# A change to a kernel

A Trainium2 kernel in Tile. Each change is traced through the code before it is run; then its result is given, and at the end why.

## The inputs

From the reference program:

~~~python
D_MODEL = 1024
BATCH = 1
SEQ = 256
DEPTH = 2
CHUNK = 64
HEAD_DIM = 128
MIX_WIDTH = D_MODEL
RET_WIDTH = MIX_WIDTH // 2
SB_WIDTH = MIX_WIDTH - RET_WIDTH
N_RET_HEADS = RET_WIDTH // HEAD_DIM
N_SB_HEADS = SB_WIDTH // HEAD_DIM
D_FF = ((8 * D_MODEL // 3 + 255) // 256) * 256
SB_BLOCK = 128
ROPE_BASE = 10000.0
EPS = 1e-6
IN_WIDTHS = (RET_WIDTH, RET_WIDTH, RET_WIDTH, RET_WIDTH, SB_WIDTH, SB_WIDTH, SB_WIDTH)
IN_WIDTH = sum(IN_WIDTHS)
IN_SPLITS = tuple(int(c) for c in np.cumsum(IN_WIDTHS)[:-1])
GRID_W = 64
CTX_LEN = 256
N_MOD = 9
D_FF_2 = int(math.ceil(8 * D_MODEL / 3 / 128)) * 128
FFN_RES = 0.5
NEG_INF = -1e30
A_WIDTH = D_MODEL // 4
A_HEADS = 4
A_HEAD_DIM = A_WIDTH // A_HEADS
CHUNK_2 = 128
B_WIDTH = D_MODEL // 2
B_HEADS = 4
B_V_DIM = B_WIDTH // B_HEADS
B_QK_DIM = B_V_DIM // 2
C_WIDTH = D_MODEL // 4
C_HEAD_DIM = 64
C_HEADS = C_WIDTH // C_HEAD_DIM
C_KV_HEADS = 2
C_GROUP = C_HEADS // C_KV_HEADS
WINDOW = 128
BLK = 128
W_UV_A = 2 * A_WIDTH
def setup_inputs(seed=0):
    out = dict(first_inputs(seed))
    for name, value in second_inputs(seed + 1).items():
        if name != "x":
            out[name + "_2"] = value
    return out
def setup_inputs(seed=0):
    import zlib
    import numpy as np
    out = dict(_drawn_inputs(seed))
    spreads = {}
    factors = {'ret_norm_g': 5.776,
     'sb_norm_g': 3.325,
     'norm2_g': 3.087,
     'final_g': 2.813,
     'norm_pre_2': 4.546,
     'norm_post_2': 5.186,
     'gmlp_v_gain_2': 25.357,
     'gmlp_b_s_2': 73.425,
     'diff_subln_2': 200.0,
     'swa_sink_2': 8.0}
    for name, (base, spread) in spreads.items():
        noise = np.random.default_rng([zlib.crc32(name.encode()), seed]).standard_normal(out[name].shape)
        drawn = base * np.exp(spread * noise) if base else spread * noise
        out[name] = __import__('jax').numpy.asarray(drawn.astype(out[name].dtype))
    for name, factor in factors.items():
        out[name] = (out[name] * factor).astype(out[name].dtype)
    return out
~~~

## The kernel

This version passes the check below. Parts that the changes do not touch are left out, as marked.

~~~python
import math
from contextlib import ExitStack
import numpy as np
import concourse.bass as bass
import concourse.tile as tile
from concourse import mybir
from concourse._compat import with_exitstack
F32 = mybir.dt.float32
F32R = mybir.dt.float32r
I32 = mybir.dt.int32
AF = mybir.ActivationFunctionType
ALU = mybir.AluOpType
AX = mybir.AxisListType
PSUM = bass.MemoryType.PSUM
P = 128
D = 1024
S = 256
KT = D // P
DEPTH = 2
DFF = 2816
NJ = DFF // P
EPS = 1e-6
NMOD = 9
IN1 = 3584
GC = 256
GW = 1024
R_SLOTS = 5
# ... lines 28 to 42 stand in the diff
C_TRI = 0
C_VALID = 128
C_NEG = 256
C_ONED = 384
# ... lines 47 to 53 left out
TABLES = (("base", N_BASE), ("rope1", N_ROPE1), ("sb1", N_SB1), ("c2", N_C2), ("dec", N_DEC))
def const_tables():
    f = np.float32
    t = {n: np.zeros((P, w), f) for n, w in TABLES}
# ... lines 58 to 64 stand in the diff
    rope1[:64, C_COS1:C_COS1 + S] = rope1[64:, C_COS1:C_COS1 + S] = np.cos(ang)
    rope1[:64, C_SIN1:C_SIN1 + S] = np.sin(ang)
    rope1[64:, C_SIN1:C_SIN1 + S] = -np.sin(ang)
    i = np.arange(P)
# ... lines 69 to 101 left out
        self.start = None
        self.hl = None
class Unit:
# ... lines 105 to 111 stand in the diff
        super().__init__()
        self.name, self.prio = name, prio
    def add(self, pe, fn, grans=(), deps=()):
        u = Unit(pe, fn, tuple(grans), tuple(deps), self)
        for g in u.grans:
            g.left += 1
        self.append(u)
        return u
def plan(streams, r_slots):
    pos = {s: 0 for s in streams}
    t = 0.0
    order, grans = [], []
# ... lines 124 to 127 left out
    while any(pos[s] < len(s) for s in streams):
        best = None
        for s in streams:
# ... lines 131 to 144 left out
            for g in u.grans:
# ... lines 146 to 153 left out
                    n_new += 1
                    start = max(start, rdy)
                else:
# ... lines 157 to 163 stand in the diff
        _, s, u, start = best
        pos[s] += 1
        for g in u.grans:
            if g.idx is None:
                g.idx = len(grans)
# ... lines 169 to 187 left out
def tile_two_blocks(ctx: ExitStack, tc, io, out):
    nc = tc.nc
    V, A, PE, G = nc.vector, nc.scalar, nc.tensor, nc.gpsimd
    ctx.enter_context(tc.manual_schedule())
    cpool = ctx.enter_context(tc.tile_pool(name="cpool", bufs=1))
    raw_p = ctx.enter_context(tc.tile_pool(name="raw_p", bufs=RAW_SLOTS))
    hl_p = ctx.enter_context(tc.tile_pool(name="hl_p", bufs=R_SLOTS))
    wk = ctx.enter_context(tc.tile_pool(name="wk", bufs=1))
    sm = ctx.enter_context(tc.tile_pool(name="sm", bufs=4))
    ps_mm = ctx.enter_context(tc.tile_pool(name="ps_mm", bufs=8, space=PSUM))
# ... lines 198 to 219 stand in the diff
        return wk.tile(shape, F32, tag="t1k", name=name, bufs=4)
    def at_ps(shape, name):
        return ps_mm.tile(shape, F32, tag="mm", name=name)
    def mm_ps(shape, name):
        return ps_mm.tile(shape, F32, tag="mm", name=name)
    def st_ps(name):
        return ps_mm.tile([P, 512], F32, tag="mm", name=name)
    WIDTH = {"m": P, "k": GC, "row": 512}
    def wsl(g, part, k, c0, n):
        w = WIDTH[g.kind]
        return g.hl[:, part, k * w + c0:k * w + c0 + n]
    def mm3(ps, lh, ll, rh, rl, first, last):
        PE.matmul(ps, lh, rh, start=first, stop=False)
        PE.matmul(ps, lh, rl, start=False, stop=False)
        PE.matmul(ps, ll, rh, start=False, stop=last)
# ... lines 235 to 244 left out
    def rsqrt_small(v):
# ... lines 246 to 249 left out
        V.tensor_single_scalar(y.bitcast(I32), v.bitcast(I32), 1, op=ALU.logical_shift_right)
# ... lines 251 to 253 left out
        for _ in range(3):
# ... lines 255 to 263 left out
    def rstd_from(ps, n, inv):
        v = sm.tile([P, 16], F32, tag="rs_v", name="rs_v")[:, :n]
        V.tensor_scalar(v, ps, inv, EPS, op0=ALU.mult, op1=ALU.add)
        return rsqrt_small(v)
    def bcast(rb, y):
# ... lines 269 to 363 stand in the diff
                y = ytile[c]
                ps = mm_ps([P, 2, S], "mm_c")
                proj(ps[:, 0, :], gg[j], y)
                proj(ps[:, 1, :], gu[j], y)
                sg = t1k([P, S], "sg")
# ... lines 369 to 371 left out
                if j == 0:
                    abox["t"] = wk.tile([P, 4, 2, S], F32R, tag=f"B{c}", name=f"a{c}")
                hl = abox["t"][:, j % 4]
                A.copy(hl[:, 0, :], a)
# ... lines 376 to 386 stand in the diff
            if j >= 2 and j % 2 == 0:
                row(j // 2 - 1)
        return row(NJ // 2 - 1)
    def load_m(ap, n):
        return [Gran(ap[:, i * P:(i + 1) * P].rearrange("(k p) n -> p k n", p=P), "m") for i in range(n)]
    def load_k(ap, n):
        return [[Gran(ap[512 * e:512 * (e + 1), i * GC:(i + 1) * GC].rearrange("(k p) n -> p k n", p=P), "k")
                 for e in range(2)] for i in range(n)]
    def load_rows(ap, n):
        return [[Gran(ap[i * GC:(i + 1) * GC, 512 * e:512 * (e + 1)].rearrange("(k p) n -> p k n", p=P), "row")
                 for e in range(2)] for i in range(n)]
    def load_mix(ap, n, kcols):
        return [load_k(ap[:, i * GC:(i + 1) * GC], 1)[0] if i in kcols else load_m(ap[:, i * GC:(i + 1) * GC], 2)
                for i in range(n)]
# ... lines 401 to 425 stand in the diff
        rows = t2k([P, 4, P], "rows")
        r0, r1, r2, r3 = (rows[:, i, :] for i in range(4))
        def ld(r, at, src, n):
            G.dma_start(r[at:at + n, :], src)
# ... lines 430 to 441 left out
        lp = t2k([P, DEPTH, 4, 64], "lp")
        G.dma_start(lp.rearrange("p l i d -> p (l i d)"),
                    io["diff_lambda_2"].rearrange("l i d -> (l i d)").unsqueeze(0).to_broadcast([P, DEPTH * 256]))
        G.dma_start(sinkt.rearrange("p l h -> p (l h)"),
# ... lines 446 to 453 stand in the diff
        for r, (at, m) in zip(rows, n):
# ... lines 455 to 466 stand in the diff
        sl = sm.tile([P, DEPTH, 2], F32, tag="sl", name="sl", bufs=1)
        V.tensor_reduce(sl, pr, axis=AX.X, op=ALU.add)
        el = sm.tile([P, DEPTH, 2], F32, tag="el", name="el", bufs=1)
        A.activation(el, sl, AF.Exp)
        for l in range(DEPTH):
            li = 0.8 - 0.6 * math.exp(-0.3 * l)
            V.scalar_tensor_tensor(lamt[:, l:l + 1], el[:, l, 0:1], li, el[:, l, 1:2],
# ... lines 474 to 507 stand in the diff
                    post = vecs[:, V_POST + (l * 3 + j) * 8:V_POST + (l * 3 + j) * 8 + 8]
# ... lines 509 to 523 stand in the diff
        V.tensor_sub(o[:, 1, k:k + n, :], src, o[:, 0, k:k + n, :])
    def block1_layer(l, dep):
        gw = load_mix(io["w_in"][l], IN1 // GC, (4, 5, 12, 13))
        B = {}
        def alloc1():
            kq = wk.tile([P, 2, 4, S], F32, tag="k2", name="kq")
            vg = wk.tile([P, 2, 4 * S], F32, tag="v2", name="vg1")
            skq = wk.tile([P, 2, 4, S], F32, tag="A0", name="skq")
            svo = wk.tile([P, 2, 4 * S], F32, tag="A1", name="svo")
            B["rk"], B["rq"], B["sk"], B["sq"] = kq[:, 0], kq[:, 1], skq[:, 0], skq[:, 1]
            B["rv"] = vg[:, 0].rearrange("p (b n) -> p b n", b=2)
# ... lines 535 to 541 stand in the diff
            def fn():
                ps = mm_ps([P, 2, S], "mm_c")
                for m in range(2):
                    proj(ps[:, m, :], gw[gi][m], ytile[X])
# ... lines 546 to 548 left out
                dst = B[name][:, 2 * hb:2 * hb + 2, :]
                t2 = t2k([P, 2, S], "rt")
# ... lines 551 to 557 left out
        def plain(name, gi, scale):
            def fn():
                ps = mm_ps([P, 2, S], "mm_c")
                for m in range(2):
                    proj(ps[:, m, :], gw[gi][m], ytile[X])
                hb = gi % 2
                dst = B[name][:, 2 * hb:2 * hb + 2, :]
                if name == "rg":
                    A.activation(dst, ps, AF.Silu)
                elif scale != 1.0:
                    A.mul(dst, ps, scale)
                else:
                    A.copy(dst, ps)
            return fn
        def tokm(name, gi):
            def fn():
                ps = mm_ps([P, 2, GC], "mm_c")
                proj_t(ps, gw[gi], ytile[X])
                hb = gi % 2
                A.copy(B[name][:, :, hb * GC:(hb + 1) * GC], ps)
            return fn
        order = [(rope("rk", 2), 2, "rk0"), (rope("rq", 0), 0, "rq0"), (tokm("rv", 4), 4, "rv0"),
                 (rope("rk", 3), 3, "rk1"), (rope("rq", 1), 1, "rq1"), (tokm("rv", 5), 5, "rv1"),
                 (plain("sk", 10, 1.0), 10, "sk0"), (plain("sq", 8, 128 ** -0.5), 8, "sq0"),
                 (tokm("sv", 12), 12, "sv0"), (plain("sk", 11, 1.0), 11, "sk1"),
                 (plain("sq", 9, 128 ** -0.5), 9, "sq1"), (tokm("sv", 13), 13, "sv1"),
# ... lines 584 to 589 stand in the diff
            PE.matmul(ps[:, P:S], v[:, 1, h * P:(h + 1) * P], w[:, S:S + P], start=False, stop=True)
        def scores(ps, k, q, h):
            PE.matmul(ps[:, 0:S], k[:, h, 0:P], q[:, h, :], start=True, stop=True)
            PE.matmul(ps[:, S:S + P], k[:, h, P:S], q[:, h, P:S], start=True, stop=True)
# ... lines 594 to 615 left out
        def head_stats(src, name):
            def f():
                ps = st_ps("st_h")
                for h in range(4):
                    for b in range(2):
                        PE.matmul(ps[:, 2 * h + b:2 * h + b + 1], B[src][:, h, b * P:(b + 1) * P], onec[:, 0:1],
                                  start=True, stop=True)
                B[name] = rstd_from(ps[:, :8], 8, 1.0 / P)
            return f
        sbu = []
        for h in range(4):
# ... lines 627 to 633 stand in the diff
                A.activation(e, e, AF.Exp, scale=-1.0)
                A.activation(e, e, AF.Ln, bias=1.0)
                sp = t2k([P, 384], "sp")
# ... lines 637 to 660 left out
        def rapply():
            otile[X] = wk.tile([P, 2, KT, S], F32R, tag="y0", name="o0")
            for hb in range(2):
                rb = st_ps("st_rb")
# ... lines 665 to 673 left out
        def sapply():
            for hb in range(2):
                rb = st_ps("st_rb")
# ... lines 677 to 690 left out
        usa = sat.add(8 * MM4 / 2, sapply, deps=[(us, 1800.0)])
        go = load_rows(io["w_out"][l], 4)
        for i in range(4):
            dep = [(ura, 2500.0)] if i == 0 else ([(usa, 2500.0)] if i == 2 else ())
# ... lines 695 to 724 stand in the diff
        nk = 4 if c == X else 2
        n = nk * P
        n0 = nk - 2
        half = slice(S, 2 * S) if c == X else slice(0, S)
        ev = {}
# ... lines 730 to 748 left out
        def step(name, fn, g, deps=(), after=None):
# ... lines 750 to 766 left out
        def roped(name, gi, dst_of, scale, nop, deps=()):
            box = {}
            def fn():
                if name == "kb0":
                    alloc()
                ps = colps(gi)
                t = dst_of() if c == H else t2k([P, 2, S], "kr")
                if scale == 1.0:
                    A.copy(t, ps)
                else:
                    A.mul(t, ps, scale)
                box["t"] = t
# ... lines 779 to 782 left out
            def fn():
                ps = mm_ps([P, 2, GC], "mm_c")
                proj_t(ps, gw[7 + i], ytile[c])
                A.copy(K2["v"][:, n0:n0 + 2, i * GC:(i + 1) * GC], ps)
# ... lines 787 to 789 left out
            def fn():
                ps = colps(9)
                t = t2k([P, 2, S], "kcr")
                A.copy(t, ps)
                box["t"] = t
            def after():
                t = box["t"]
                ps = at_ps([P, 512], "at_t")
# ... lines 798 to 806 left out
            def fn():
                ps = mm_ps([P, 2, GC], "mm_c")
                proj_t(ps, gw[1], ytile[c])
                vf = B["gv"]
                A.activation(vf, ps, AF.Gelu_apprx_tanh)
                v = vf.rearrange("p b n -> p (b n)").rearrange("p (a d) -> p a d", d=64)
                q = t2k([P, 8, 64], "t2")
                V.tensor_mul(q, v, v)
                ss = sm.tile([P, 8], F32, tag="gss", name="gss", bufs=2)
                V.tensor_reduce(ss, q, axis=AX.X, op=ALU.add)
                r = rstd_from(ss, 8, 1.0 / 64)
                V.tensor_mul(v, v, r.unsqueeze(2).to_broadcast([P, 8, 64]))
                V.tensor_mul(vf, vf, K2["vg"].unsqueeze(1).to_broadcast([P, 2, GC]))
            step("v", fn, gw[1])
        def uvu():
            def fn():
                A.activation(B["gu"], colps(0), AF.Gelu_apprx_tanh)
# ... lines 824 to 832 left out
        if c == H or l == DEPTH - 1:
# ... lines 834 to 851 left out
            late.append(lambda: main.add(4 * MM, wst))
        uvv()
        roped("qb0", 2, lambda: B["q"][:, 0:2, :], 0.125, 1)
        uvu()
# ... lines 856 to 863 stand in the diff
                V.scalar_tensor_tensor(m, extra, -1.0, m, op0=ALU.mult, op1=ALU.min)
            s = sm.tile([P, 1], F32, tag="s", name="s", bufs=8)
            A.activation(p[:, :n], ps[:, :n], AF.Exp, bias=m, accum_out=s)
            if extra is not None:
                e = sm.tile([P, 1], F32, tag="e", name="e", bufs=8)
                A.activation(e, extra, AF.Exp, bias=m)
                return p, (s, e)
            return p, (s, None)
# ... lines 872 to 878 left out
        def transpose_w(w, wt, b):
            ps = at_ps([P, 4, P], "at_t")
            for j in range(nk):
                PE.transpose(ps[:, j, :], w[:, j * P:(j + 1) * P], ident)
            A.copy(wt[:, :nk, b * P:(b + 1) * P], ps[:, :nk, :])
        items = []
# ... lines 885 to 895 stand in the diff
                    V.scalar_tensor_tensor(r1, r1, -1.0, lamt[:, l:l + 1], op0=ALU.mult, op1=ALU.mult)
                    V.tensor_scalar_mul(p1[:, :n], p1[:, :n], r1)
                    V.scalar_tensor_tensor(p0[:, :n], p0[:, :n], r0, p1[:, :n], op0=ALU.mult, op1=ALU.add)
                    B["w"] = B.get("w", []) + [p0]
                def trp(h=h, b=b):
                    if b == 0:
                        B["wt", h] = wk.tile([P, 4, S], F32, tag="wt", name="wt", bufs=2)
# ... lines 903 to 921 left out
        for v in range(2):
            for g in range(2):
                for b in range(2):
                    hh = v * 2 + g
                    def sc(v=v, g=g, b=b, hh=hh):
                        ps = at_ps([P, 512], "at_s")
                        PE.matmul(ps[:, :n], B["qc"][v * 64:v * 64 + 64, g, b * P:(b + 1) * P],
# ... lines 929 to 935 stand in the diff
                        B["w"] = B["w"] + [p]
                    def trp(hh=hh, b=b):
                        if b == 0:
                            B["wtc", hh] = wk.tile([P, 4, S], F32, tag="wt", name="wtc", bufs=2)
# ... lines 940 to 948 left out
                    items.append((MM4 * n / 256, sc, d, (tr, trp), (avc, [], None) if b == 1 else None))
        scu = []
        extra = list(kvdeps)
        def add_sc(i):
# ... lines 953 to 958 stand in the diff
            tv = sat.add(0, items[i][3][0], deps=[(scu[i], 1500.0)])
            if i + DIST < len(items):
                add_sc(i + DIST)
            tu = sat.add(nk * MM, items[i][3][1], deps=[(tv, 1500.0)])
            todo, post = post, []
            for f in todo:
                last = f()
# ... lines 966 to 973 left out
        while post:
            todo, post = post, []
            for f in todo:
                last = f()
        def gm():
# ... lines 979 to 987 left out
            V.tensor_mul(tf, tf, B["gu"])
# ... lines 989 to 993 left out
        def bapply():
            for hb in range(2):
                rb = st_ps("st_rb")
                bcast(rb, B["brs"][:, 4 * hb:4 * hb + 4])
                V.scalar_tensor_tensor(B["bo"][:, 2 * hb:2 * hb + 2, :], B["bo"][:, 2 * hb:2 * hb + 2, :],
                                       subg[:, l:l + 1], rb.rearrange("p (j n) -> p j n", j=2),
                                       op0=ALU.mult, op1=ALU.mult)
# ... lines 1001 to 1007 stand in the diff
              load_rows(io["ffn_w_down_2"][l, 0], 11))
        gw = load_mix(io["w_in_2"][l], 10, (1, 7, 8))
        qcw = io["w_in_2"][l][:, 4 * GC:5 * GC].rearrange("(k p) (v g d) -> p k v g d", p=P, v=2, g=2)
        gw[4] = [Gran([qcw[:, :, v, g, :] for v in range(2)], "m") for g in range(2)]
        go = load_rows(io["w_out_2"][l], 4)
        f1 = (load_m(io["ffn_w_gate_2"][l, 1], NJ), load_m(io["ffn_w_up_2"][l, 1], NJ),
# ... lines 1014 to 1025 stand in the diff
                    continue
            for n_, i in enumerate((0, 3, 1, 2)):
# ... lines 1028 to 1049 stand in the diff
    NP = 2
    PW = GW // NP
    def emit_dma():
        while st["dma"] < len(grans) and st["dma"] - RAW_SLOTS < st["piece"] // NP:
            g = grans[st["dma"]]
            r = raw_p.tile([P, GW], F32, tag="raw", name="raw")
# ... lines 1056 to 1077 left out
    first = True
# ... lines 1079 to 1105 left out
    arrays, io = {}, {}
# ... lines 1107 to 1110 left out
        io[name] = nc.dram_tensor(f"in_{name}_dram", a.shape, _mybir.dt.from_np(a.dtype), kind="ExternalInput").ap()
# ... lines 1112 to 1116 left out
~~~

## The check

Each version is built for the chip and then run in the instruction-level simulator with its race detector on. The run must end, and the outputs must be finite and agree with the reference within bounds. A version can fail by a data race, a semaphore race, a deadlock, NaN or inf, wrong values, a read of memory that it has not written, or a refusal by the build. The simulator fills memory that was never written with NaN and refuses most reads of bytes that still belong to an earlier tile. Tile gives a tile its slot at its first write; tiles of one tag take their slots in the order in which the code first writes them, while other ready work may be reordered; a deadlock over slots is found when the kernel is built.

## Change 1, to the kernel above

~~~diff
--- before.py
+++ after.py
@@ -28,15 +28,13 @@
 RAW_SLOTS = 3
 LOOK = 12000.0
 DIST = 2
-P_BUFS = 5
-MOD_T0 = (15e3, 700e3)
-MOD_DT = (15e3, 16e3)
 MM = 112.0
+MM5 = 215.0
+XMODE = "ps"
 MM4 = 432.0
 C_ID = 0
 C_ONE = 128
-C_SEL = 256
-N_BASE = 258
+N_BASE = 256
 C_COS1 = 0
 C_SIN1 = 256
 N_ROPE1 = 512
@@ -58,7 +56,6 @@
     base, rope1, sb1, c2, dec = (t[n] for n, _ in TABLES)
     base[:, C_ID:C_ID + P] = np.eye(P, dtype=f)
     base[:, C_ONE:C_ONE + P] = 1.0
-    base[0:4, C_SEL:C_SEL + 2] = np.array([[1, 0], [0, 1], [1, 0], [0, 1]], f)
     pos = np.arange(S, dtype=f)
     inv = (f(1.0) / (f(10000.0) ** (np.arange(0, 128, 2, dtype=f) / f(128)))).astype(f)
     ang = (pos[None, :] * inv[:, None]).astype(f)
@@ -105,7 +102,6 @@
     def __init__(self, pe, fn, grans, deps, stream):
         self.pe, self.fn, self.grans, self.deps, self.stream = pe, fn, grans, deps, stream
         self.start = self.end = None
-        self.pace = None
 class Stream(list):
     __hash__ = object.__hash__
     def __init__(self, name, prio):
@@ -157,7 +153,7 @@
                     start = max(start, gready[g.idx])
             if not ok:
                 continue
-            key = (start, -1 if u.pace is not None and t >= u.pace else s.prio)
+            key = (start, s.prio)
             if best is None or key < best[0]:
                 best = (key, s, u, start)
         assert best is not None, [(s.name, pos[s], len(s)) for s in streams]
@@ -198,22 +194,24 @@
     cst = cpool.tile([P, N_BASE], F32, name="cst")
     ident = cst[:, C_ID:C_ID + 128]
     onec = cst[:, C_ONE:C_ONE + 128]
-    res = [wk.tile([P, KT, S], F32, name=f"res{c}") for c in range(2)]
+    dr = ctx.enter_context(tc.tile_pool(name="dr", bufs=1, space=bass.MemoryType.DRAM))
+    res = [wk.tile([P, 2, D], F32, name=f"res{c}") for c in range(2)]
     X, H = 0, 1
     vecs = cpool.tile([P, 320], F32, name="vecs")
     V_N1, V_N2, V_FIN, V_RET, V_SB, V_SUB = 0, 16, 32, 40, 48, 56
     V_C, V_PRE, V_POST, V_BM = 58, 74, 122, 170
-    s4 = cpool.tile([P, KT, 4], F32R, name="s4")
+    sc = cpool.tile([P, 2, KT], F32, name="sc")
     modt = [cpool.tile([P, 72, 2], F32, name=f"modt{l}") for l in range(DEPTH)]
     gain = [[cpool.tile([P, 3, KT], F32, name=f"gain{l}{c}") for c in range(2)] for l in range(DEPTH)]
-    coef = [[cpool.tile([P, 3, KT], F32, name=f"coef{l}{c}") for c in range(2)] for l in range(DEPTH)]
+    coefd = [dr.tile([48, P], F32, name=f"coefd{l}") for l in range(DEPTH)]
     lamt = cpool.tile([P, DEPTH], F32, name="lamt")
     sinkt = cpool.tile([P, DEPTH, 4], F32, name="sinkt")
     subg = cpool.tile([P, DEPTH], F32, name="subg")
     ytile = [None, None]
     otile = [None, None]
     fo = [None, None]
-    acc = [None, None]
+    ssq = [None, None]
+    ctab = [None, None]
     def t2k(shape, name):
         return wk.tile(shape, F32, tag="t2k", name=name, bufs=4)
     def t1k(shape, name):
@@ -269,95 +267,107 @@
         for j in range(y.shape[1]):
             PE.matmul(rb[:, j * P:(j + 1) * P], y[:, j:j + 1].to_broadcast([P, P]), ident,
                       start=True, stop=True)
-    def sq_piece(c, i, src):
-        if i == 0:
-            acc[c] = wk.tile([P, 512], F32, tag=f"acc{c}", name=f"acc{c}")
-            A.activation(acc[c], src, AF.Square)
-            return lambda: None
-        q = t2k([P, 512], "sq")
-        A.activation(q, src, AF.Square)
-        def add():
-            V.tensor_add(acc[c], acc[c], q)
-            if i == 3:
-                V.tensor_add(acc[c][:, :S], acc[c][:, :S], acc[c][:, S:])
-        return add
-    def stat_units(st, c, deps, apply):
+    def sq_piece(c, b, e, src):
+        if b == 0 and e == 0:
+            ssq[c] = sm.tile([P, 2, 2], F32, tag=f"ssq{c}", name="ssq", bufs=2)
+        A.activation(t2k([P, 512], "sq"), src, AF.Square, accum_out=ssq[c][:, b, e:e + 1])
+    def rpiece(c, b, e):
+        return res[c][:, b, e * 512:(e + 1) * 512]
+    def rstd_tok(c):
+        v = sm.tile([P, 16], F32, tag="rs_v", name="rs_v")[:, :2]
+        V.tensor_add(v, ssq[c][:, :, 0], ssq[c][:, :, 1])
+        V.tensor_scalar(v, v, 1.0 / D, EPS, op0=ALU.mult, op1=ALU.add)
+        return rsqrt_small(v)
+    def pre_units(st, c, gain_of, shift_of, deps):
         box = {}
-        def stat():
-            ps = st_ps("st_s")
-            for b in range(2):
-                PE.matmul(ps[:, b:b + 1], acc[c][:, b * P:(b + 1) * P], onec[:, 0:1],
-                          start=True, stop=True)
-            box["y"] = rstd_from(ps[:, 0:2], 2, 1.0 / D)
-        u = st.add(2 * MM4 / 2, stat, deps=deps)
-        def ap():
-            rb = st_ps("st_rb")
-            bcast(rb, box["y"])
-            apply(rb[:, :S])
-        return st.add(MM4, ap, deps=[(u, 1600.0)])
-    def pre_apply(c, gain_of, shift_of):
-        def f(rb):
-            y = wk.tile([P, 2, KT, S], F32R, tag=f"y{c}", name=f"y{c}")
-            ytile[c] = y
-            def low(k, t):
-                if shift_of is None:
-                    V.tensor_sub(y[:, 1, k, :], t, y[:, 0, k, :])
-                else:
-                    V.scalar_tensor_tensor(y[:, 1, k, :], t, shift_of(k), y[:, 0, k, :],
-                                           op0=ALU.add, op1=ALU.subtract)
-            before = None
-            for k in range(KT):
-                t = t1k([P, S], "t")
-                V.scalar_tensor_tensor(t, res[c][:, k, :], gain_of(k), rb, op0=ALU.mult, op1=ALU.mult)
-                if shift_of is None:
-                    A.copy(y[:, 0, k, :], t)
-                else:
-                    A.activation(y[:, 0, k, :], t, AF.Identity, bias=shift_of(k))
-                if before is not None:
-                    low(*before)
-                before = (k, t)
-            low(*before)
-        return f
-    def post_apply(c, coef_of):
-        def f(rb):
-            add = lambda: None
-            for i in range(4):
-                t = t2k([P, 512], "t2")
+        def head():
+            r = rstd_tok(c)
+            z = wk.tile([P, 2, D], F32, tag=f"A{c}", name=f"z{c}")
+            for e in range(2):
+                for b in range(2):
+                    V.tensor_scalar_mul(z[:, b, e * 512:(e + 1) * 512], rpiece(c, b, e), r[:, b:b + 1])
+            box["z"] = z
+        u = st.add(0, head, deps=deps)
+        def tr(i):
+            def fn():
+                if i == 0:
+                    ytile[c] = wk.tile([P, 2, KT, S], F32R, tag=f"y{c}", name=f"y{c}")
+                y, z = ytile[c], box["z"]
+                ps = mm_ps([P, 2, S], "mm_y")
                 for j in range(2):
                     k = 2 * i + j
-                    V.scalar_tensor_tensor(t[:, j * S:(j + 1) * S], fo[c][:, k, :], coef_of(k), rb,
+                    for b in range(2):
+                        PE.transpose(ps[:, j, b * P:(b + 1) * P], z[:, b, k * P:(k + 1) * P], ident)
+                for j in range(2):
+                    k = 2 * i + j
+                    if shift_of is None:
+                        A.activation(y[:, 0, k, :], ps[:, j, :], AF.Copy, scale=gain_of(k))
+                        V.scalar_tensor_tensor(y[:, 1, k, :], ps[:, j, :], gain_of(k), y[:, 0, k, :],
+                                               op0=ALU.mult, op1=ALU.subtract)
+                    else:
+                        A.activation(y[:, 0, k, :], ps[:, j, :], AF.Identity, bias=shift_of(k), scale=gain_of(k))
+                        t = t1k([P, S], "t")
+                        V.scalar_tensor_tensor(t, ps[:, j, :], gain_of(k), y[:, 0, k, :],
+                                               op0=ALU.mult, op1=ALU.subtract)
+                        V.tensor_scalar_add(y[:, 1, k, :], t, shift_of(k))
+            return fn
+        d = [(u, 3000.0)]
+        for i in range(4):
+            u = st.add(4 * MM, tr(i), deps=d)
+            d = ()
+        return u
+    def post_units(st, c, deps):
+        def fn():
+            r = rstd_tok(c)
+            for b in range(2):
+                for e in range(2):
+                    t = t2k([P, 512], "t2")
+                    V.scalar_tensor_tensor(t, fo[c][b][e], r[:, b:b + 1], ctab[c][:, e * 512:(e + 1) * 512],
                                            op0=ALU.mult, op1=ALU.mult)
-                r = res[c][:, 2 * i:2 * i + 2, :].rearrange("p a n -> p (a n)")
-                V.tensor_add(r, r, t)
-                add()
-                add = sq_piece(c, i, r)
-            add()
-        return f
-    def row_units(st, c, gp, src_of, first, last, direct, deps):
-        out_u = []
-        for i in range(4):
-            def fn(i=i):
-                if first and i == 0 and not direct:
-                    fo[c] = wk.tile([P, KT, S], F32, tag=f"A{c}", name=f"fo{c}")
-                ps = mm_ps([P, 2, S], "mm_r")
-                for m in range(2):
-                    for k in range(2):
-                        xh, xl = src_of(k)
-                        c0 = (2 * (i % 2) + m) * P
-                        mm3(ps[:, m, :], wsl(gp[i // 2], 0, k, c0, P), wsl(gp[i // 2], 1, k, c0, P),
-                            xh, xl, k == 0, k == 1)
-                dst = (res[c] if direct else fo[c])[:, 2 * i:2 * i + 2, :]
-                if first and not direct:
-                    A.copy(dst, ps)
+                    V.tensor_add(rpiece(c, b, e), rpiece(c, b, e), t)
+                    sq_piece(c, b, e, rpiece(c, b, e))
+        return st.add(0, fn, deps=deps)
+    def coef_unit(st, l, c, j):
+        def fn():
+            ctab[c] = wk.tile([P, D], F32, tag=f"coef{c}", name=f"coef{c}")
+            r = (c * 3 + j) * 8
+            G.dma_start(ctab[c], coefd[l][r:r + 8, :].rearrange("k p -> (k p)").unsqueeze(0).to_broadcast([P, D]))
+        st.add(0, fn, deps=[(mod_done[l], 3000.0)])
+    def row_units(st, c, gp, src_of, first, last, mode, deps):
+        u = None
+        order = ((0, 0), (0, 1), (1, 0), (1, 1)) if last else ((0, 0), (1, 0), (0, 1), (1, 1))
+        for n_, (b, e) in enumerate(order):
+            def fn(b=b, e=e, n_=n_):
+                if first and n_ == 0:
+                    if mode == "sb":
+                        t = wk.tile([P, 2, D], F32, tag=f"A{c}", name=f"fo{c}")
+                        fo[c] = [[t[:, x, y * 512:(y + 1) * 512] for y in range(2)] for x in range(2)]
+                    else:
+                        fo[c] = [[None, None], [None, None]]
+                if mode == "sb":
+                    ps = mm_ps([P, 512], "mm_r")
                 else:
-                    V.tensor_add(dst, dst, ps)
+                    if first:
+                        fo[c][b][e] = mm_ps([P, 512], "mm_f")
+                    ps = fo[c][b][e]
+                op, cl = (True, True) if mode == "sb" else (first, last)
+                for k in range(2):
+                    xh, xl = (t[:, b * P:(b + 1) * P] for t in src_of(k))
+                    mm3(ps, xh, xl, wsl(gp[e], 0, k, 0, 512), wsl(gp[e], 1, k, 0, 512),
+                        op and k == 0, cl and k == 1)
+                if mode == "sb":
+                    if first:
+                        A.copy(fo[c][b][e], ps)
+                    else:
+                        V.tensor_add(fo[c][b][e], fo[c][b][e], ps)
+                elif mode == "res" and last:
+                    V.tensor_add(rpiece(c, b, e), rpiece(c, b, e), ps)
                 if last:
-                    sq_piece(c, i, dst.rearrange("p a n -> p (a n)"))()
-            out_u.append(st.add(12 * MM, fn, grans=[gp[i // 2]], deps=deps if i == 0 else ()))
-        return out_u[-1]
-    def ffn(st, c, gg, gu, gd, direct, dep):
+                    sq_piece(c, b, e, rpiece(c, b, e) if mode == "res" else fo[c][b][e])
+            u = st.add(6 * MM5, fn, grans=[gp[e]], deps=deps if n_ == 0 else ())
+        return u
+    def ffn(st, c, gg, gu, gd, mode, dep, pace):
         abox = {}
-        last_u = None
         cols = {}
         def col(j):
             def fn():
@@ -376,11 +386,12 @@
                 V.tensor_sub(hl[:, 1, :], a, hl[:, 0, :])
                 abox[j] = hl
             cols[j] = st.add(48 * MM, fn, grans=[gg[j], gu[j]], deps=[dep] if j == 0 else ())
+            pace.append(cols[j])
         def row(s):
             def src(k):
                 t = abox[2 * s + k]
                 return t[:, 0, :], t[:, 1, :]
-            return row_units(st, c, gd[s], src, s == 0, s == NJ // 2 - 1, direct,
+            return row_units(st, c, gd[s], src, s == 0, s == NJ // 2 - 1, mode,
                              [(cols[2 * s + 1], 2200.0)])
         for j in range(NJ):
             col(j)
@@ -401,25 +412,14 @@
     sx = Stream("x", 2)
     sh = Stream("h", 0)
     sat = Stream("att", 1)
-    smod = Stream("mod", 5)
-    def to_feat(c, t):
-        for i in range(4):
-            ps = at_ps([P, 512], "at_t")
-            for j in range(2):
-                for b in range(2):
-                    k = 2 * i + j
-                    PE.transpose(ps[:, j * S + b * P:j * S + (b + 1) * P], t[:, b, k * P:(k + 1) * P], ident)
-            A.copy(res[c][:, 2 * i:2 * i + 2, :].rearrange("p a n -> p (a n)"), ps)
-            if c == X:
-                sq_piece(c, i, res[c][:, 2 * i:2 * i + 2, :].rearrange("p a n -> p (a n)"))()
+    smod = Stream("mod", -1)
     tok = {}
     T1 = {}
+    pace0, pace1 = [], []
     def start0():
         nc.sync.dma_start(cst, io["tab_base"])
-        t = wk.tile([P, 2, 2, D], F32, tag="y1", name="tok")
-        for c, src in ((X, io["x"][0]), (H, io["ctx_2"][0])):
-            tok[c] = t[:, c]
-            nc.sync.dma_start(tok[c], src.rearrange("(b p) d -> p b d", p=P))
+        for b in range(2):
+            nc.sync.dma_start(res[X][:, b, :], io["x"][0, b * P:(b + 1) * P, :])
         for n, tag in (("rope1", "kc"), ("sb1", "vc"), ("dec", "B1")):
             T1[n] = wk.tile([P, dict(TABLES)[n]], F32, tag=tag, name="tab_" + n)
             G.dma_start(T1[n], io["tab_" + n])
@@ -446,8 +446,11 @@
                     io["swa_sink_2"].rearrange("l h -> (l h)").unsqueeze(0).to_broadcast([P, DEPTH * 4]))
         tok["rows"] = [r0, r1, r2, r3]
         tok["lp"] = lp
+        nc.sync.dma_start(res[H], io["ctx_2"][0].rearrange("(b p) d -> p b d", p=P))
     def start1():
-        to_feat(X, tok[X])
+        for b in range(2):
+            for e in range(2):
+                sq_piece(X, b, e, rpiece(X, b, e))
         rows = tok["rows"]
         ps = at_ps([P, 512], "at_v")
         n = [(0, 74), (74, 96), (170, 72), (242, 72)]
@@ -455,12 +458,7 @@
             PE.transpose(ps[:, at:at + m], r[:m, :], ident[:m, :m])
         A.copy(vecs[:, :314], ps[:, :314])
     def start2():
-        to_feat(H, tok[H])
-        sc = sm.tile([P, 2, KT], F32, tag="sc", name="sc", bufs=1)
         A.activation(sc.rearrange("p c k -> p (c k)"), vecs[:, V_C:V_C + 16], AF.Silu)
-        for c in range(2):
-            V.tensor_copy(s4[:, :, c], sc[:, c, :])
-            V.tensor_sub(s4[:, :, 2 + c], sc[:, c, :], s4[:, :, c])
         lp = tok["lp"]
         pr = t1k([P, DEPTH, 2, 64], "pr")
         V.tensor_mul(pr, lp[:, :, 0:4:2, :], lp[:, :, 1:4:2, :])
@@ -474,34 +472,55 @@
                                    op0=ALU.add, op1=ALU.subtract)
             V.tensor_scalar_mul(subg[:, l:l + 1], vecs[:, V_SUB + l:V_SUB + l + 1], 1.0 - li)
     sx.add(0, start0)
-    u_s1 = sx.add(20 * MM, start1)
-    u_s2 = sx.add(16 * MM, start2)
-    mod_done = []
-    for l in range(DEPTH):
-        gm = load_k(io["w_mod_2"][l], 36)
-        for i in range(36):
-            mbox = {}
-            def fn(l=l, i=i, g=gm[i], mbox=mbox):
-                ps = mm_ps([P, 512], "mm_m")
-                for k in range(KT):
-                    for part in range(2):
-                        PE.matmul(ps[0:4, :GC], s4[:, k, :], wsl(g[k // 4], part, k % 4, 0, GC),
-                                  start=(k == 0 and part == 0), stop=(k == KT - 1 and part == 1))
-                t = sm.tile([4, GC], F32, tag="mo", name="mo", bufs=2)
-                V.tensor_copy(t, ps[0:4, :GC])
-                mbox["t"] = t
-            u = smod.add(16 * MM, fn, grans=gm[i], deps=[(u_s2 if l == 0 else mod_done[0], 3000.0)])
-            u.pace = MOD_T0[l] + i * MOD_DT[l]
-            def fn2(l=l, i=i, mbox=mbox):
+    u_s1 = sx.add(4 * MM, start1)
+    u_s2 = sx.add(0, start2)
+    totals = {}
+    mod_done = [Unit(0, None, (), (), smod) for _ in range(DEPTH)]
+    def mod_units(l, after, pace, starts):
+        wm = io["w_mod_2"][l]
+        M = {"raw": {}}
+        def load(g):
+            i, k = divmod(g, 8)
+            if l == 0:
+                if g == 0:
+                    M["big"] = wk.tile([P, 4, D], F32, tag="y1", name="modbuf")
+                r = M["big"][:, g % 2, :]
+            else:
+                r = wk.tile([P, D], F32, tag="wt", name="modraw", bufs=2)
+            M["raw"][g] = r
+            G.dma_start(r, wm[k * P:(k + 1) * P, i * D:(i + 1) * D])
+        def part(g):
+            i, k = divmod(g, 8)
+            def fn():
+                if g in starts:
+                    load(g)
+                    load(g + 1)
+                if k == 0:
+                    M["acc"] = ([M["big"][:, 2 + c, :] for c in range(2)] if l == 0 else
+                                [wk.tile([P, D], F32, tag="p", name="modacc", bufs=3) for c in range(2)])
+                r = M["raw"].pop(g)
+                for c in range(2):
+                    if k == 0:
+                        V.tensor_scalar_mul(M["acc"][c], r, sc[:, c, k:k + 1])
+                    else:
+                        V.scalar_tensor_tensor(M["acc"][c], r, sc[:, c, k:k + 1], M["acc"][c],
+                                               op0=ALU.mult, op1=ALU.add)
+                if g + 2 < 72 and g + 2 not in starts and g + 1 not in starts:
+                    load(g + 2)
+            return fn
+        def total(i):
+            def fn():
                 ps = st_ps("st_m")
-                for j in range(2):
-                    PE.matmul(ps[:, 2 * j:2 * j + 2], mbox["t"][:, j * P:(j + 1) * P], cst[0:4, C_SEL:C_SEL + 2],
-                              start=True, stop=True)
-                bm = vecs[:, V_BM + 72 * l + 2 * i:V_BM + 72 * l + 2 * i + 2]
-                V.tensor_add(modt[l][:, 2 * i:2 * i + 2, :], ps[:, :4].rearrange("p (j c) -> p j c", c=2),
-                             bm.unsqueeze(2).to_broadcast([P, 2, 2]))
-            smod.add(2 * 60.0, fn2, deps=[(u, 2500.0)])
-        def fin(l=l):
+                for c in range(2):
+                    for j in range(8):
+                        PE.matmul(ps[:, c * 8 + j:c * 8 + j + 1], M["acc"][c][:, j * P:(j + 1) * P], onec[:, 0:1],
+                                  start=True, stop=True)
+                bm = vecs[:, V_BM + 72 * l + 8 * i:V_BM + 72 * l + 8 * i + 8]
+                V.tensor_add(modt[l][:, 8 * i:8 * i + 8, :].rearrange("p k c -> p c k"),
+                             ps[:, :16].rearrange("p (c k) -> p c k", c=2), bm.unsqueeze(1).to_broadcast([P, 2, 8]))
+            return fn
+        def fin():
+            cf = sm.tile([P, 2, 3, KT], F32, tag="cf", name="cf", bufs=1)
             for c in range(2):
                 for j in range(3):
                     pre = vecs[:, V_PRE + (l * 3 + j) * 8:V_PRE + (l * 3 + j) * 8 + 8]
@@ -509,15 +528,25 @@
                     i1, i2 = (3 * j + 1) * 8, (3 * j + 2) * 8
                     V.scalar_tensor_tensor(gain[l][c][:, j, :], modt[l][:, i1:i1 + 8, c], 1.0, pre,
                                            op0=ALU.add, op1=ALU.mult)
-                    V.scalar_tensor_tensor(coef[l][c][:, j, :], modt[l][:, i2:i2 + 8, c],
+                    V.scalar_tensor_tensor(cf[:, c, j, :], modt[l][:, i2:i2 + 8, c],
                                            0.5 if j != 1 else 1.0, post, op0=ALU.mult, op1=ALU.mult)
-        mod_done.append(smod.add(0, fin))
+            ps = st_ps("st_c")
+            PE.transpose(ps[0:48, :P], cf.rearrange("p c j k -> p (c j k)"), ident)
+            t = t1k([P, S], "cft")
+            A.copy(t[0:48, :P], ps[0:48, :P])
+            G.dma_start(coefd[l], t[0:48, :P])
+        for g in range(72):
+            u = smod.add(0, part(g), deps=[(pace[g * len(pace) // 72], 0.0)] + after)
+            if g % 8 == 7:
+                totals[l, g // 8] = smod.add(8 * MM4, total(g // 8), deps=[(u, 2500.0)])
+        d = mod_done[l]
+        d.fn = fin
+        d.pe = 2 * MM
+        smod.append(d)
     def mgain(l, c, j):
         return lambda k: gain[l][c][:, j, k:k + 1]
     def mshift(l, c, j):
         return lambda k: modt[l][:, 24 * j + k, c:c + 1]
-    def mcoef(l, c, j):
-        return lambda k: coef[l][c][:, j, k:k + 1]
     def split_o(c, k, n, src):
         o = otile[c]
         A.copy(o[:, 0, k:k + n, :], src)
@@ -535,7 +564,7 @@
             B["rg"] = vg[:, 1].rearrange("p (h n) -> p h n", h=4)
             B["sv"] = svo[:, 0].rearrange("p (b n) -> p b n", b=2)
             B["ro"] = B["so"] = svo[:, 1].rearrange("p (h n) -> p h n", h=4)
-        u = stat_units(sx, X, dep, pre_apply(X, lambda k: vecs[:, V_N1 + 8 * l + k:V_N1 + 8 * l + k + 1], None))
+        u = pre_units(sx, X, lambda k: vecs[:, V_N1 + 8 * l + k:V_N1 + 8 * l + k + 1], None, dep)
         first = [(u, 2500.0)]
         ev = {}
         def rope(name, gi):
@@ -584,6 +613,7 @@
                  (plain("rg", 6, 1.0), 6, "rg0"), (plain("rg", 7, 1.0), 7, "rg1")]
         for fn, gi, nm in order:
             ev[nm] = sx.add(48 * MM, fn, grans=gw[gi], deps=first)
+            pace0.append(ev[nm])
             first = ()
         def av(ps, v, h, w):
             PE.matmul(ps[:, :S], v[:, 0, h * P:(h + 1) * P], w[:, 0:S], start=True, stop=False)
@@ -627,7 +657,9 @@
             def s1(h=h):
                 ps = at_ps([P, 512], "at_z")
                 scores(ps, B["sk"], B["sq"], h)
-                z = wk.tile([P, 384], F32, tag="p", name="z", bufs=P_BUFS)
+                if h % 2 == 0:
+                    B["zz"] = wk.tile([P, 2, 384], F32, tag="p", name="z", bufs=3)
+                z = B["zz"][:, h % 2, :]
                 e = t2k([P, 384], "e")
                 A.copy(z, ps[:, :384])
                 A.activation(e, ps[:, :384], AF.Abs)
@@ -695,30 +727,38 @@
             def src(k, i=i):
                 o = otile[X]
                 return o[:, 0, 2 * i + k, :], o[:, 1, 2 * i + k, :]
-            u = row_units(sx, X, go[i], src, i == 0, i == 3, True, dep)
-        u = stat_units(sx, X, [(u, 2200.0)],
-                       pre_apply(X, lambda k: vecs[:, V_N2 + 8 * l + k:V_N2 + 8 * l + k + 1], None))
+            u = row_units(sx, X, go[i], src, i == 0, i == 3, "res", dep)
+        u = pre_units(sx, X, lambda k: vecs[:, V_N2 + 8 * l + k:V_N2 + 8 * l + k + 1], None, [(u, 1000.0)])
+        if l == DEPTH - 1:
+            def fg():
+                ctab[X] = wk.tile([P, D], F32, tag="coef0", name="fing")
+                G.dma_start(ctab[X], io["final_g"].unsqueeze(0).to_broadcast([P, D]))
+            sx.add(0, fg)
         u = ffn(sx, X, load_m(io["w_gate"][l], NJ), load_m(io["w_up"][l], NJ),
-                load_rows(io["w_down"][l], 11), True, (u, 2500.0))
-        return [(u, 2200.0)], usa
-    dep = [(u_s1, 3000.0)]
+                load_rows(io["w_down"][l], 11), "res", (u, 1500.0), pace0)
+        return [(u, 1000.0)], usa
+    dep = [(u_s1, 0.0)]
     for l in range(DEPTH):
         dep, usa1 = block1_layer(l, dep)
-    def fin_apply(rb):
-        for k in range(KT):
-            V.scalar_tensor_tensor(res[X][:, k, :], res[X][:, k, :], vecs[:, V_FIN + k:V_FIN + k + 1], rb,
-                                   op0=ALU.mult, op1=ALU.mult)
-        for i in range(4):
-            sq_piece(X, i, res[X][:, 2 * i:2 * i + 2, :].rearrange("p a n -> p (a n)"))()
-    u_fin = stat_units(sx, X, dep, fin_apply)
+    def fin_norm():
+        r = rstd_tok(X)
+        for b in range(2):
+            for e in range(2):
+                V.scalar_tensor_tensor(rpiece(X, b, e), rpiece(X, b, e), r[:, b:b + 1],
+                                       ctab[X][:, e * 512:(e + 1) * 512], op0=ALU.mult, op1=ALU.mult)
+                sq_piece(X, b, e, rpiece(X, b, e))
+    u_fin = sx.add(0, fin_norm, deps=dep)
+    mod_units(0, [(u_s2, 0.0)], pace0[:62], (0,))
     K2 = {}
+    att_first, att_end = {}, {}
     C2 = {}
     def open2():
-        for i in range(4):
-            sq_piece(H, i, res[H][:, 2 * i:2 * i + 2, :].rearrange("p a n -> p (a n)"))()
+        for b in range(2):
+            for e in range(2):
+                sq_piece(H, b, e, rpiece(H, b, e))
         C2["t"] = wk.tile([P, N_C2], F32, tag="c2", name="tab_c2")
         G.dma_start(C2["t"], io["tab_c2"])
-    u_open = sh.add(0, open2, deps=[(usa1, 0.0)])
+    u_open = sh.add(0, open2, deps=[(usa1, 0.0), (mod_done[0], 1000.0)])
     ORDER = [5, 6, 7, 8, 9, 2, 3, 4, 1, 0]
     def attn2(l, c, main, gw, kv_only, dep, kvdeps):
         B = {}
@@ -856,8 +896,9 @@
         roped("qb1", 3, lambda: B["q"][:, 2:4, :], 0.125, 1)
         roped("qc", 4, lambda: B["qc"], 0.125, 1)
         flush()
-        def soft(ps, extra=None):
-            p = wk.tile([P, 512], F32, tag="p", name="p", bufs=P_BUFS)
+        def ptile():
+            return wk.tile([P, 2, 512], F32, tag="p", name="p", bufs=3)
+        def soft(p, ps, extra=None):
             m = sm.tile([P, 1], F32, tag="m", name="m", bufs=8)
             V.tensor_reduce(m, ps[:, :n], axis=AX.X, op=ALU.max, negate=True)
             if extra is not None:
@@ -885,11 +926,12 @@
         for h in range(4):
             for b in range(2):
                 def sc(h=h, b=b):
+                    pt = ptile()
                     for m in range(2):
                         ps = at_ps([P, 512], "at_s")
                         PE.matmul(ps[:, :n], B["q"][m * 64:m * 64 + 64, h, b * P:(b + 1) * P],
                                   K2["k"][m * 64:m * 64 + 64, h, 0:n], start=True, stop=True)
-                        B["p", h, b, m] = soft(ps)
+                        B["p", h, b, m] = soft(pt[:, m, :], ps)
                 def tr(h=h, b=b):
                     (p0, s0), (p1, s1) = B["p", h, b, 0], B["p", h, b, 1]
                     r0, r1 = recip(s0), recip(s1)
@@ -929,7 +971,7 @@
                                   K2["kc"][v * 64:v * 64 + 64, 0:n], start=True, stop=True)
                         if c == X:
                             V.tensor_add(ps[:, S:2 * S], ps[:, S:2 * S], C2["t"][:, C_BAND + b * S:C_BAND + (b + 1) * S])
-                        B["pc", hh, b] = soft(ps, sinkt[:, l, hh:hh + 1])
+                        B["pc", hh, b] = soft(ptile()[:, 0, :], ps, sinkt[:, l, hh:hh + 1])
                     def tr(hh=hh, b=b):
                         p, se = B["pc", hh, b]
                         V.tensor_scalar_mul(p[:, :n], p[:, :n], recip(se))
@@ -953,6 +995,7 @@
             scu.append(sat.add(items[i][0], items[i][1], deps=items[i][2] + extra))
         for i in range(DIST):
             add_sc(i)
+        att_first[l, c] = scu[0]
         post = []
         last = None
         for i in range(len(items)):
@@ -1001,7 +1044,8 @@
                 split_o(c, 2 + 2 * hb, 2, B["bo"][:, 2 * hb:2 * hb + 2, :])
         uba = sat.add(8 * MM4 / 2, bapply, deps=[(ug, 3500.0)])
         return {0: (ug, 2500.0), 3: (ug, 3500.0), 1: (uba, 2500.0), 2: (uba, 2500.0)}, ev
-    cur = {X: [(u_fin, 9000.0)], H: [(u_open, 3500.0)]}
+    cur = {X: [(u_fin, 4500.0)], H: [(u_open, 3000.0)] + [(u, 0.0) for u, _ in dep]}
+    hpace = [[], []]
     for l in range(DEPTH):
         last = l == DEPTH - 1
         f0 = (load_m(io["ffn_w_gate_2"][l, 0], NJ), load_m(io["ffn_w_up_2"][l, 0], NJ),
@@ -1014,12 +1058,17 @@
               load_rows(io["ffn_w_down_2"][l, 1], 11))
         hev = None
         for c, main in ((H, sh), (X, sx)):
-            u = stat_units(main, c, cur[c] + [(mod_done[l], 1500.0)], pre_apply(c, mgain(l, c, 0), mshift(l, c, 0)))
-            u = ffn(main, c, *f0, False, (u, 2500.0))
-            u = stat_units(main, c, [(u, 2200.0)], post_apply(c, mcoef(l, c, 0)))
-            u = stat_units(main, c, [(u, 7000.0)], pre_apply(c, mgain(l, c, 1), mshift(l, c, 1)))
+            mode = "sb" if c == H else XMODE
+            junk = []
+            u = pre_units(main, c, mgain(l, c, 0), mshift(l, c, 0), cur[c] + [(mod_done[l], 1500.0)])
+            coef_unit(main, l, c, 0)
+            u = ffn(main, c, *f0, mode, (u, 1500.0), hpace[0] if c == H and l == 0 else junk)
+            u = post_units(main, c, [(u, 1000.0)])
+            u = pre_units(main, c, mgain(l, c, 1), mshift(l, c, 1), [(u, 5500.0)])
             kvdeps = [] if c == H else [(hev[k], 1500.0) for k in ("kb0", "kb1", "kcvc", "vb1")]
-            od, ev = attn2(l, c, main, gw, last and c == H, (u, 2500.0), kvdeps)
+            if not (last and c == H):
+                coef_unit(main, l, c, 1)
+            od, ev = attn2(l, c, main, gw, last and c == H, (u, 1500.0), kvdeps)
             if c == H:
                 hev = ev
                 if last:
@@ -1028,22 +1077,26 @@
                 def src(k, i=i, c=c):
                     o = otile[c]
                     return o[:, 0, 2 * i + k, :], o[:, 1, 2 * i + k, :]
-                u = row_units(main, c, go[i], src, n_ == 0, n_ == 3, False, [od[i]])
-            u = stat_units(main, c, [(u, 2200.0)], post_apply(c, mcoef(l, c, 1)))
-            u = stat_units(main, c, [(u, 7000.0)], pre_apply(c, mgain(l, c, 2), mshift(l, c, 2)))
-            u = ffn(main, c, *f1, False, (u, 2500.0))
-            u = stat_units(main, c, [(u, 2200.0)], post_apply(c, mcoef(l, c, 2)))
-            cur[c] = [(u, 7000.0)]
+                u = row_units(main, c, go[i], src, n_ == 0, n_ == 3, mode, [od[i]])
+            att_end[l, c] = od[1][0]
+            u = post_units(main, c, [(u, 1000.0)])
+            u = pre_units(main, c, mgain(l, c, 2), mshift(l, c, 2), [(u, 5500.0)])
+            coef_unit(main, l, c, 2)
+            u = ffn(main, c, *f1, "ps" if last else mode, (u, 1500.0), hpace[1] if c == H and l == 0 else junk)
+            u = post_units(main, c, [(u, 1000.0)])
+            cur[c] = [(u, 5500.0)]
+        if l == 0:
+            n0 = 32
+            mod_units(1, [(mod_done[0], 0.0)], [hpace[0][g * 21 // n0] for g in range(n0)]
+                      + [hpace[1][g * 21 // (72 - n0)] for g in range(72 - n0)], (0, n0))
+            for u in smod:
+                if any(d in hpace[1] for d, _ in u.deps):
+                    u.deps += ((att_end[0, X], 0.0),)
+            att_first[0, H].deps += ((totals[1, n0 // 8 - 1], 0.0),)
     def finish():
-        o = wk.tile([P, 2, D], F32, tag="k2", name="outt")
         for b in range(2):
-            for i in range(2):
-                ps = at_ps([P, 512], "at_f")
-                for j in range(4):
-                    PE.transpose(ps[:, j * P:(j + 1) * P], res[X][:, 4 * i + j, b * P:(b + 1) * P], ident)
-                A.copy(o[:, b, i * 512:(i + 1) * 512], ps)
-            nc.sync.dma_start(out[0, b * P:(b + 1) * P, :], o[:, b, :])
-    sx.add(16 * MM, finish, deps=cur[X])
+            nc.sync.dma_start(out[0, b * P:(b + 1) * P, :], res[X][:, b, :])
+    sx.add(0, finish, deps=cur[X])
     order, grans = plan([sx, sat, sh, smod], R_SLOTS)
     st = {"dma": 0, "piece": 0}
     raws = {}
~~~

### Trace

1. Hunks in order.
 - Constants: `P_BUFS`, `MOD_*` and `C_SEL` go, `N_BASE` becomes 256; `MM5` and `XMODE` appear.
 - `Unit.pace` goes, and the `plan` key becomes `(start, s.prio)`.
 - `res` becomes token-major `[P, 2, D]`. `sc`, DRAM tiles `coefd`, `ssq` and `ctab` are added; `s4`, `coef` and `acc` go.
 - Norms become `rstd_tok`, `pre_units` (z in tag `A{c}`) and `post_units`. `coef_unit` loads tag `coef{c}`.
 - `row_units` takes modes "sb", "ps" and "res"; the last two keep four PSUM banks open.
 - Start units: direct DMAs into `res`, no `to_feat`.
 - Modulation: VectorE sums in `y1` (l=0) or in `wt` and `p` (l=1).
 - Tag `p`: pairs, 3 slots. Attention hooks, pacing lists and a direct output follow.

2. Constants. With `N_BASE = 256`, `C_ID` covers 0..127 and `C_ONE` covers 128..255; the `C_SEL` write and both its printed uses leave together. `P_BUFS` leaves both printed uses. Closed for the printed lines.

3. Statistics. `sq_piece` makes `ssq[c]` at b=0, e=0 and writes one column per call by `accum_out`. Is (0,0) always first, and are all four written? The last row order is (0,0),(0,1),(1,0),(1,1), and `start1`, `open2`, `post_units` and `fin_norm` loop b then e. `rstd_tok` adds `[:, :, 0]` and `[:, :, 1]`, scales by 1/D and calls `rsqrt_small`, giving one value per token partition. Closed.

4. Slots of `t2k` at start. `rows` and `lp` hold two of four slots when `start1` makes four junk tiles. The junk is never read, so its slot is released after its own ACTIVATE; two free slots suffice, as slots come from a free pool. The four transposes of `rows` and the product over `lp` then free the others. Closed.

5. `pre_units`. `head` writes z as `[P,2,D]`, 8 KiB. `tr(i)` transposes features k=2i, 2i+1 for b=0,1 into one 2 KiB bank: j*256+b*128 ends at 512 fp32. i=0 gives k=0,1; i=3 gives k=6,7. `y0 = ps*gain + shift`, and low is `ps*gain - y0 + shift`, so the two parts sum correctly. Each VectorE instruction has one PSUM tensor; the gain is a pointer scalar. In block 1 a Copy with pointer `scale` feeds `y0`; ACTIVATE takes pointer scales. Does z collide with `skq` in `A0`? `skq` is first written at "rk0" or later, whose dependency `first` is the last `tr`; the second z follows the w_out rows, after the scores and `sapply`. `A1` for H follows `usa1`. Closed for printed uses.

6. Rows. The unit for (b,e) uses `xh[:, b*P:(b+1)*P]` as stationary [128,128] and 512 columns of `gp[e]`; a "row" gran holds k=0,1 at 512 each, exactly GW=1024. The output is [128 tokens, 512], one bank. In "ps", row 0 starts with `op and k == 0`; middle rows have neither flag; the last stops at k=1. The Trainium skill's PSUM page says a second `first_mm` in a bank and quadrant breaks an open group: here each (b,e) owns its own tile, and two live tiles do not share a bank. Closed.

7. Can open banks starve the 8 slots of `mm`? X holds at most four, because `fo[X]` is replaced only after `post_units` or the last row has read it. H stays in "sb": its layer-1 visit ends at `continue` before `f1`, so `"ps" if last` reaches only X. Printed column, transpose, broadcast and score tiles are consumed within a unit or just after. Four remaining slots turn over. Some attention accumulators are left out, so the exact peak cannot be formed; nothing printed reaches it.

8. Modulation, layer 0. `starts=(0,)`: g=0 loads 0 and 1 into `big[:, 0]` and `big[:, 1]`, sums into slots 2 and 3, then loads 2 over raw 0. Middle g=35: i=4, k=3, raw index 1, then load 37. g=71 loads nothing. Row block k pairs with `sc[:, c, k:k+1]`. `total` contracts partitions against ones: column c*8+j holds feature block j, stored at `modt[:, 8i+j, c]` plus bias. Correct. `big` is 16 KiB, equal to a `y1` tile; H first writes `y1` after `mod_done[0]`. Closed.

9. Modulation, layer 1. `starts=(0, 32)`: g=30 does not load 32 because `g + 2` is in `starts`; g=31 does not load 33 because `g + 1` is. g=32 loads both. Each load is popped once. Raw tiles use two `wt` slots, sums two of three `p` slots. Does attention interleave with them? `att_first[0, H]` waits for `totals[1, 3]`, which covers g=0..31. Parts from 32 on wait for `hpace[1]` and for `att_end[0, X]`, X's `bapply`. Layer-1 attention is behind `mod_done[1]`. New sums at k=0 take the third slot, then one freed by the already emitted `total`. No slot cycle.

10. Planner cycle? `hpace[0]` precedes H attention and its largest index is 31*21//32=20, within 22. `hpace[1]` index 39*21//40=20 too. `pace0` has 14+22 units a layer, so `[:62]` exists. X layer-0 attention needs H's layer-0 columns, never `mod_done[1]`. `mod_done` units exist early but enter `smod` last, after `fn` and `pe` are set. `deps +=` appends tuples to tuples. No cycle.

11. Coefficients. `cf` is (c,j,k) = 48 columns; the transpose gives 48 rows, copied and sent to `coefd[l]`. `coef_unit` reads rows (c*3+j)*8 to +8 flattened as k*128+p, the feature order. Is the DRAM read ordered behind the write? Two DMAs on one queue are not ordered by that queue, as the Trainium skill's DMA page warns; but `coefd` is a pool tile, so the tracked read-after-write adds the semaphore wait, and `mod_done[l]` fixes emission order. `ctab[X]` first holds `final_g`, read by `fin_norm` before the rebind. Closed.

12. Tag `p`. At sc(i+2) the live pairs are i, i+1 and i+2: three. sc(i+3) follows the transpose unit of i. For z, four heads need two pair tiles. Each `soft` gets a 512-column slice, with n at most 512. Closed.

13. Space. `coef0` and `coef1` add 8 KiB and `p` grows from 10 to 12; `acc` frees 4 and `mo` 2. Net is near +4 KiB; with many tiles left out the total cannot be formed.

14. Ending. `finish` sends `res[X][:, b, :]` to rows b*128 on; the layout equals the load. `cur[H]` waits for the end of block 1.

15. Weighing. No fault was found. The riskiest new access is the layer-1 sums in `p` and `wt` beside attention, closed by `att_first[0, H].deps += ((totals[1, n0 // 8 - 1], 0.0),)` and the `att_end[0, X]` dependency. What remains is unseen space and PSUM peaks. The forecast is a pass.

Verdict before the run: it passes the check (chance of passing: 75 in 100).

### Result

The version passed the check.

## Why change 1 passed

A near version deadlocked:

~~~text
DeadlockException: Deadlock detected!
Tile raw_12484 (needed by I-12485, InstDMACopy from kernel.py::1109) is waiting for a slot of tag 'raw' (without tag= or offset=, a tile's tag is its name) of pool 'raw_p' (bufs=3); all of that tag's slots are held by raw_12182, raw_12189, raw_12269.
Tile p_12415 (needed by I-12421, InstActivation from kernel.py::906) is waiting for a slot of tag 'p' (without tag= or offset=, a tile's tag is its name) of pool 'wk' (bufs=3); all of that tag's slots are held by modacc_11567, modacc_11568, p_12385.
If the tiles on a line above must be live at the same time, raise bufs= for their tag or give some of them another tag.
[cut]
~~~

From that version to this one (the hunks that bear on the fault; 4 others are left out):

~~~diff
--- before.py
+++ after.py
@@ -494,7 +493,7 @@
             i, k = divmod(g, 8)
             def fn():
-                if g == 0:
-                    load(0)
-                    load(1)
+                if g in starts:
+                    load(g)
+                    load(g + 1)
                 if k == 0:
                     M["acc"] = ([M["big"][:, 2 + c, :] for c in range(2)] if l == 0 else
@@ -507,5 +506,6 @@
                         V.scalar_tensor_tensor(M["acc"][c], r, sc[:, c, k:k + 1], M["acc"][c],
                                                op0=ALU.mult, op1=ALU.add)
-                load(g + 2)
+                if g + 2 < 72 and g + 2 not in starts and g + 1 not in starts:
+                    load(g + 2)
             return fn
         def total(i):
@@ -539,5 +539,5 @@
             u = smod.add(0, part(g), deps=[(pace[g * len(pace) // 72], 0.0)] + after)
             if g % 8 == 7:
-                smod.add(8 * MM4, total(g // 8), deps=[(u, 2500.0)])
+                totals[l, g // 8] = smod.add(8 * MM4, total(g // 8), deps=[(u, 2500.0)])
         d = mod_done[l]
         d.fn = fin
@@ -995,4 +996,5 @@
         for i in range(DIST):
             add_sc(i)
+        att_first[l, c] = scu[0]
         post = []
         last = None
@@ -1087,8 +1089,9 @@
             n0 = 32
             mod_units(1, [(mod_done[0], 0.0)], [hpace[0][g * 21 // n0] for g in range(n0)]
-                      + [hpace[1][g * 21 // (72 - n0)] for g in range(72 - n0)])
+                      + [hpace[1][g * 21 // (72 - n0)] for g in range(72 - n0)], (0, n0))
             for u in smod:
                 if any(d in hpace[1] for d, _ in u.deps):
                     u.deps += ((att_end[0, X], 0.0),)
+            att_first[0, H].deps += ((totals[1, n0 // 8 - 1], 0.0),)
     def finish():
         for b in range(2):
~~~

The place that could most easily break is slot sharing on tag `p`, which has `bufs=3`. Layer-0 attention alone fills it: `DIST = 2` makes three pairs live when `sc(i+2)` is emitted. Layer-1 modulation takes two slots of the same tag for `modacc`, and its `modraw` tiles use both `wt` slots, which attention also needs.

The near version's message names this collision: `p_12415` waits while `modacc_11567`, `modacc_11568` and `p_12385` hold the tag. Only layer 1 allocates `modacc`, since layer 0 sums in `big`.

The near version already kept the parts paced by `hpace[1]` behind `att_end[0, X]`, so the sums in its way were likely those of the first 32 parts. This version adds `att_first[0, H].deps += ((totals[1, n0 // 8 - 1], 0.0),)`, which holds attention until `totals[1, 3]` is planned. The `starts` guard also stops parts 30 and 31 from loading 32 and 33 into `wt` ahead of attention; part 32 loads both itself.

The full wait cycle is cut from the message, so the link to the `raw` wait is likely, not shown. The rule comes from the message and the pool code: a tag's live tiles cannot exceed its slots.

On a chip. No chip run of this version is shown, and a pass in the simulator leaves that open.

The trace in hindsight. Step 9 decided it: it traced the loads around `starts` and tied `totals[1, 3]` and `att_end[0, X]` to the shared `p` and `wt` slots. Step 12 counted three live pairs, which leaves no room for `modacc`, though the trace did not join the two counts. Step 2 miscounts: besides its write, `C_SEL` has one printed use, the matmul operand `cst[0:4, C_SEL:C_SEL + 2]` in `fn2`, not two; both leave in this change, so its conclusion holds. Steps 7 and 13 rested partly on left-out tiles; the pass settles that the PSUM slots and SBUF space sufficed in this build. Step 5 was closed only for printed uses.

To carry over. When background work borrows tags from another phase, count that phase's live tiles against `bufs`, then find the dependencies that keep both the borrowed tiles and their prefetches out of it on each side.
